# A change to a kernel

A Trainium2 kernel in Tile. Each change is traced through the code before it is run; then its result is given, and at the end why.

## The inputs

From the reference program:

~~~python
D_MODEL = 1024
BATCH = 1
SEQ = 1024
DEPTH = 1
DEC_BATCH = 8
DEC_SEQ = 8
PAST_LEN = 8192
PAGE_SIZE = 128
N_META = 16
CONV_W = 4
CHUNK = 64
LRU_W = 256
LRU_BLOCKS = 4
LRU_BD = LRU_W // LRU_BLOCKS
LRU_C = 8.0
ML_H = 4
ML_D = 96
ML_W = ML_H * ML_D
GLA_H = 4
GLA_DK = 48
GLA_DV = 96
GLA_KW = GLA_H * GLA_DK
GLA_VW = GLA_H * GLA_DV
GLA_RANK = 16
GLA_TAU = 16.0
MIX_W = LRU_W + ML_W + GLA_VW
IN_SIZES = (LRU_W, LRU_W, ML_W, ML_W, GLA_KW, GLA_KW, GLA_VW, GLA_VW, GLA_RANK)
D_IN = 2 * LRU_W + 2 * ML_W + 2 * GLA_KW + 2 * GLA_VW + GLA_RANK
D_FF = 2816
EPS = 1e-6
kernel_name = 'hymba_style_rglru_mlstm_gla_macaron_step'
_first_inputs = setup_inputs
_narrow_inputs = setup_inputs
~~~

The reference program's inputs, by name, type and shape:

~~~text
x_prompt: float32 [1, 1024, 1024]
x_sample: float32 [8, 8, 1024]
state_lru_h: float32 [1, 8, 256]
state_lru_conv: float32 [1, 8, 3, 256]
state_mlstm_C: float32 [1, 8, 4, 96, 96]
state_mlstm_n: float32 [1, 8, 4, 96]
state_mlstm_m: float32 [1, 8, 4]
state_mlstm_conv: float32 [1, 8, 3, 384]
state_gla_S: float32 [1, 8, 4, 48, 96]
meta_tokens: float32 [16, 1024]
ffn1_norm_g: float32 [1, 1024]
ffn1_w1: float32 [1, 1024, 2816]
ffn1_w3: float32 [1, 1024, 2816]
ffn1_w2: float32 [1, 2816, 1024]
mix_norm_g: float32 [1, 1024]
w_in: float32 [1, 1024, 2448]
lru_conv_w: float32 [1, 4, 256]
lru_conv_b: float32 [1, 256]
lru_wa: float32 [1, 4, 64, 64]
lru_ba: float32 [1, 256]
lru_wx: float32 [1, 4, 64, 64]
lru_bx: float32 [1, 256]
lru_lambda: float32 [1, 256]
ml_conv_w: float32 [1, 4, 384]
ml_conv_b: float32 [1, 384]
ml_wq: float32 [1, 4, 96, 96]
ml_wk: float32 [1, 4, 96, 96]
ml_wv: float32 [1, 4, 96, 96]
ml_w_if: float32 [1, 1152, 8]
ml_b_if: float32 [1, 8]
ml_norm_g: float32 [1, 384]
ml_skip: float32 [1, 384]
gla_w_up: float32 [1, 16, 192]
gla_b_up: float32 [1, 192]
gla_norm_g: float32 [1, 384]
w_out: float32 [1, 1024, 1024]
ffn2_norm_g: float32 [1, 1024]
ffn2_w1: float32 [1, 1024, 2816]
ffn2_w3: float32 [1, 1024, 2816]
ffn2_w2: float32 [1, 2816, 1024]
final_norm_g: float32 [1024]
~~~

## The kernel

This version passes the check below. Parts that the changes do not touch are left out, as marked.

~~~python
from contextlib import ExitStack
import concourse.bass as bass
import concourse.tile as tile
from concourse import mybir
from concourse._compat import with_exitstack
F32 = mybir.dt.float32
F32R = mybir.dt.float32r
BF16 = mybir.dt.bfloat16
I32 = mybir.dt.int32
AF = mybir.ActivationFunctionType
OP = mybir.AluOpType
AX = mybir.AxisListType
PSUM = bass.MemoryType.PSUM
# ... lines 14 to 16 left out
T = 1104
EPS = 1e-6
NB = [336, 384, 384]
OFF = [0, 336, 720]
CHUNKS = [[(0, 80), (80, 128), (208, 128)], [(0, 128), (128, 128), (256, 128)], [(0, 128), (128, 128), (256, 128)]]
NSEG = 8
GELU_C = 0.7978845608028654
BOOST = 2500
@with_exitstack
def tile_step(ctx, tc, A, O):
    nc = tc.nc
    V, S, G, PE = nc.vector, nc.scalar, nc.gpsimd, nc.tensor
    cst = ctx.enter_context(tc.tile_pool(name="cst", bufs=1))
# ... lines 30 to 43 stand in the diff
        G.affine_select(out, out, pattern=pattern, compare_op=op, fill=fill, base=base, channel_multiplier=cm)
    ident = C([128, 128], "ident")
    G.memset(ident, 1.0)
    sel(ident, [[1, 128]], OP.is_equal, 0, -1)
    ones = C([128, 128], "ones")
    G.memset(ones, 1.0)
    vs1 = C([8, 128], "vstage1")
    nc.scalar.dma_start(vs1, A["ffn1_norm_g"].rearrange("(k p) -> k p", p=128))
    vs = C([128, 128], "vstage")
    G.memset(vs, 0.0)
    row = {}
    r0 = 0
    for nm, k in (
        ("mix_norm_g", 8), ("ffn2_norm_g", 8), ("final_norm_g", 8),
        ("lru_conv_w", 8), ("lru_conv_b", 2), ("lru_ba", 2), ("lru_bx", 2), ("lru_lambda", 2),
        ("ml_conv_w", 12), ("ml_conv_b", 3), ("ml_skip", 3), ("ml_norm_g", 3), ("gla_norm_g", 3),
    ):
        nc.scalar.dma_start(vs[r0 : r0 + k, :], A[nm].rearrange("(k p) -> k p", p=128))
        row[nm] = r0
        r0 += k
    row["gla_b_up"] = r0
    nc.scalar.dma_start(
        vs[r0 : r0 + 2, :].rearrange("a (h c) -> a h c", h=2)[:, :, 0:48],
        A["gla_b_up"].rearrange("(a h c) -> a h c", a=2, h=2),
    )
    vec = C([128, 128], "vec")
    g1 = C([128, 8], "g1")
    def vc(nm, k=0, p=128):
        if nm == "ffn1_norm_g":
# ... lines 73 to 84 stand in the diff
    def rsq(tp, v, p, n, tag=""):
        y = tp.tile([128, 4], F32, tag="rsy" + tag, name="rsy")[:p, :n]
        a = tp.tile([128, 4], F32, tag="rsa" + tag, name="rsa")[:p, :n]
        V.tensor_scalar(a.bitcast(I32), v.bitcast(I32), 1, None, OP.arith_shift_right)
        V.tensor_scalar(y.bitcast(I32), a.bitcast(I32), -1.0, float(0x5F3759DF), OP.mult, OP.add)
        for _ in range(3):
            V.tensor_tensor(a, y, y, OP.mult)
# ... lines 92 to 104 stand in the diff
        if k == 0:
            sums[b] = tp.tile([128, 384], F32, tag="acc", name="acc", bufs=2)[:, :n]
            S.activation(sums[b], X[:, 0, :n], AF.Square)
        else:
            s = tp.tile([128, 384], F32, tag="sq", name="sq")[:, :n]
            S.activation(s, X[:, k, :n], AF.Square)
            V.tensor_tensor(sums[b], sums[b], s, OP.add)
# ... lines 112 to 118 stand in the diff
        if m0 < 128:
            V.memset(v, 1.0)
            V.tensor_scalar(v[:m0, :1], ss[:m0, :1], 1.0 / D, EPS, OP.mult, OP.add)
            V.tensor_scalar(v[:, 1:3], ss[:, 1:3], 1.0 / D, EPS, OP.mult, OP.add)
        else:
            V.tensor_scalar(v[:, :3], ss[:, :3], 1.0 / D, EPS, OP.mult, OP.add)
        return rsq(tp, v[:, :3], 128, 3)
# ... lines 126 to 132 stand in the diff
            PE.matmul(q[:, o : o + m], ones[:m, :], d[:m, :m], start=True, stop=True)
        rb[b] = big.tile([128, n], F32, tag=f"rb{b}", name=f"rb{b}")
        S.copy(rb[b], q[:, :n])
    rb = {}
    def wload(*parts):
        raw = wp.tile([128, 8, 128], F32, tag="raw", name="wraw")
        for c, w, src in parts:
            if src is None:
                G.memset(raw[:, :, c : c + w], 0.0)
            else:
                nc.sync.dma_start(raw[:, :, c : c + w], src)
        hi = wp.tile([128, 8, 128], F32R, tag="whi", name="whi")
        lo = wp.tile([128, 8, 128], F32R, tag="wlo", name="wlo")
        split(hi, lo, raw)
        return hi, lo
    def gemm3(p, w, x, ks, wsl, xsl):
        i, tot = 0, 3 * len(ks)
        for ww, xx in ((w[0], x[0]), (w[0], x[1]), (w[1], x[0])):
            for k in ks:
                PE.matmul(p, wsl(ww, k), xsl(xx, k), start=i == 0, stop=i == tot - 1)
                i += 1
    def ffn(tp, X, w1, w3, w2, done):
        GRP = 2
        w1r = w1.rearrange("(k p) f -> p k f", p=128)
        w3r = w3.rearrange("(k p) f -> p k f", p=128)
        for f0 in range(0, NFB, GRP):
            hs = {}
            for f in range(f0, f0 + GRP):
                u1 = wload((0, 128, w1r[:, :, f * 128 : f * 128 + 128]))
                u3 = wload((0, 128, w3r[:, :, f * 128 : f * 128 + 128]))
                for b in range(3):
                    n = NB[b]
                    p1, p3 = pa("p1"), pa("p3")
                    for p, u in ((p1, u1), (p3, u3)):
                        gemm3(p[:, :n], u, slots[b], range(8), lambda w, k: w[:, k, :], lambda x, k: x[:, k, :n])
                    t1 = tp.tile([128, 384], F32, tag="w0", name="t1")[:, :n]
                    t3 = tp.tile([128, 384], F32, tag="w1", name="t3")[:, :n]
                    h = tp.tile([128, 384], F32, tag="w2", name="h")[:, :n]
                    V.tensor_tensor(t1, p1[:, :n], rb[b], OP.mult)
                    S.activation(h, t1, AF.Tanh, scale=0.5)
                    V.tensor_tensor(t3, p3[:, :n], rb[b], OP.mult)
                    V.scalar_tensor_tensor(h, h, 1.0, t1, OP.add, OP.mult)
                    V.tensor_tensor(h, h, t3, OP.mult)
                    hh = tp.tile([128, 384], F32R, tag=f"hh{f - f0}{b}", name="hh", bufs=1)
                    hl = tp.tile([128, 384], F32R, tag=f"hl{f - f0}{b}", name="hl", bufs=1)
                    split(hh[:, :n], hl[:, :n], h)
                    hs[f - f0, b] = (hh, hl)
            u2 = [
                wload((0, 128, w2[f * 128 : f * 128 + 128, :].rearrange("p (k c) -> p k c", c=128)))
                for f in range(f0, f0 + GRP)
            ]
            for b in range(3):
                n = NB[b]
                for d in range(8):
                    p = py("p2")
                    i = 0
                    for g in range(GRP):
                        (wh, wl), (hh, hl) = u2[g], hs[g, b]
                        for w, x in ((wh, hh), (wh, hl), (wl, hh)):
                            PE.matmul(p[:, :n], w[:, d, :], x[:, :n], start=i == 0, stop=i == 3 * GRP - 1)
                            i += 1
# ... lines 194 to 216 stand in the diff
        2: [(1, 64, 128, 0), (2, 0, 32, 64)],
        3: [(2, 32, 64, 0), (2, 64, 128, 32)],
    }
    def kslots(h):
        return sorted({(kb, h - kb) for kb, *_ in PIECES[h]})
    def mix(ph):
        psum_phase(ph, "p2", 2, 0)
        pools = {
            k: ph.enter_context(tc.tile_pool(name="p2" + k, bufs=n, space=PSUM, reuse_waits="tile"))
            for k, n in (("m", 2), ("n", 1), ("g", 2), ("h", 1))
        }
# ... lines 228 to 239 stand in the diff
            return U([128, 388], "t", 4)[:, : 4 * e].rearrange("p (h e) -> p h e", h=4)
        def GT(p=128, n=384):
# ... lines 242 to 390 stand in the diff
            for nm, k in (("ur", 2), ("gr", 2), ("um", 3), ("qk", 4), ("v", 3), ("z", 3), ("g", 3))
        }
        def unit(nm, i):
            c0 = {"ur": 0, "gr": 256, "um": 512, "z": 896, "qk": 1280, "v": 1664, "g": 2048}[nm]
            if nm == "qk":
                c = c0 + 96 * i
                mid = wr[:, :, 2432:2448] if i == 2 else None
# ... lines 398 to 401 left out
            for b in range(3):
                n = NB[b]
                p = pa("pw")
                gemm3(p[:, :n], u, slots[b], range(8), lambda w, k: w[:, k, :], lambda x, k: x[:, k, :n])
                st = U([128, 384], "stg", 3)[:, :n]
                if nm == "qk" and i < 2:
                    V.scalar_tensor_tensor(st, p[:, :n], 48**-0.5, rb[b], OP.mult, OP.mult)
                else:
                    V.tensor_tensor(st, p[:, :n], rb[b], OP.mult)
                if nm == "z":
                    S.activation(st, st, AF.Tanh, scale=0.5)
# ... lines 413 to 462 left out
        def lru(b):
            n = NB[b]
            hs8 = U([128, 2, 8], "hs8", 1) if b == 0 else None
            for c in range(2):
                ur, gr = U([128, 3, 388], "um", 1)[:, 0, :], U([128, 384], "gr", 1)
# ... lines 468 to 514 left out
        def mprep(b):
            n = NB[b]
            um = U([128, 3, 388], "um", 1)
            for k in range(3):
                ext_load(b, um[:, k, :], "um", k, 2 + k)
            if b == 0:
                cm, rows = U([128, 3, 384], "cm", 1), row0
            else:
                cm = late(0)[:, 1152 * b - 1152 : 1152 * b].rearrange("p (k t) -> p k t", k=3)
                rows = late(1)[:, 1152 + 384 * b : 1536 + 384 * b]
# ... lines 525 to 531 left out
            if b == 0:
                u0 = U([128, 3, 80], "u0", 1)
# ... lines 534 to 574 left out
            for j, (o, m) in enumerate(CHUNKS[b]):
                d0 = rm0[:4, :] if m == 80 else ones[:4, :]
# ... lines 577 to 591 left out
            for j, (o, m) in enumerate(CHUNKS[b]):
# ... lines 593 to 600 left out
                else:
                    if j == 0:
                        mp = mcar
                    else:
                        c = 15 if (b == 0 and j == 1) else o - 1
                        mp = mm[:, c : c + 1]
# ... lines 607 to 611 left out
        def m1(b, j, prep):
            cm, rows, kTs, v1s = prep
# ... lines 614 to 644 left out
            P = U([128, 4, 128], "wP", 2)
# ... lines 646 to 656 left out
        def m2(b, j, x):
            cm, o, m, kT, v1, q, P, et = x
            num = T4(97)
            if m == 80:
# ... lines 661 to 668 left out
                ns = U([96, 8, 4], "ns", 1)
                for h in range(4):
# ... lines 671 to 683 left out
                    for s0, ns_ in ((0, 5), (5, 4)):
                        vx = U([128, 5, 97], "vx", 1)[:, :ns_]
# ... lines 686 to 725 left out
        def m3(b, j, x):
            cm, o, m, num, et = x
            dn = U([128, 4], "dn")[:m]
            V.scalar_tensor_tensor(dn, num[:m, :, 96], -1.0, num[:m, :, 96], OP.mult, OP.max)
            V.tensor_tensor(dn, dn, et[:m, 32:36], OP.max)
            V.reciprocal(dn, dn)
            sq = T4()
            S.activation(sq[:m], num[:m, :, 0:96], AF.Square)
            ss = U([128, 4], "ssm")[:m]
            V.tensor_reduce(ss, sq[:m], AX.X, OP.add)
            V.tensor_tensor(ss, ss, dn, OP.mult)
            V.scalar_tensor_tensor(ss, ss, 1.0 / 96.0, dn, OP.mult, OP.mult)
            V.tensor_scalar(ss, ss, EPS, None, OP.add)
            rr = rsq(mt, ss, m, 4, "m")
            V.tensor_tensor(rr, rr, dn, OP.mult)
            hn = sq
            for h in range(4):
                S.mul(hn[:m, h, :], num[:m, h, 0:96], rr[:, h : h + 1])
            z = U([128, 3, 128], "z", 1)
            nc.sync.dma_start(z[:, :, :m], zd["z"][:, :, OFF[b] + o : OFF[b] + o + m])
            y = TT().rearrange("p (k t) -> p k t", k=3)
            for k in range(3):
                S.mul(y[:, k, :m], cm[:, k, o : o + m], skh[:, k : k + 1])
            p = to_f(pn2, hn, m)
# ... lines 750 to 756 stand in the diff
                PE.transpose(pn[:4, 0:96], c1[:, :, 96], ident[:96, :96])
                nt = U([32, 128], "cst")
                S.copy(nt[:4, :96], pn[:4, 0:96])
                nc.scalar.dma_start(O["p_n"], nt[:4, :96])
        def to_f(pool, src, m):
            p = pool("pyT").rearrange("p (k t) -> p k t", k=4)
            s = src.rearrange("p h e -> p (h e)")
            for k in range(3):
                PE.transpose(p[:, k, :m], s[:m, k * 128 : k * 128 + 128], ident[:m, :m])
            return p
        def gprep(b):
            n = NB[b]
            alr = U([128, 384], "gr", 1)
            nc.sync.dma_start(alr[:, :n], zd["qk"][:, 2, OFF[b] : OFF[b] + n])
            bc = U([128, 2, 384], "bc", 1) if b == 0 else late(1)[:, 768 * b - 768 : 768 * b].rearrange("p (a t) -> p a t", a=2)
            for a in range(2):
                p = pg1("plg")
                PE.matmul(p[:, :n], wup[:, a, :], alr[:, :n], start=True, stop=True)
                mn, l = GT(128, n), GT(128, n)
                V.tensor_scalar(mn, p[:, :n], bup16[:, a : a + 1], 0.0, OP.add, OP.min)
                S.activation(l, p[:, :n], AF.Abs, scale=16.0, bias=vc("gla_b_up", a))
                S.activation(l, l, AF.Exp, scale=-1.0)
                S.activation(l, l, AF.Ln, bias=1.0)
                V.scalar_tensor_tensor(mn, l, -1.0 / 16.0, mn, OP.mult, OP.add)
                for o, m in CHUNKS[b]:
                    d0 = rm0 if m == 80 else ones
                    V.tensor_tensor_scan(bc[:, a, o : o + m], d0, mn[:, o : o + m], 0.0, OP.mult, OP.add)
            return bc
        def g1(b, j, bc):
            o, m = CHUNKS[b][j]
            to = OFF[b] + o
# ... lines 788 to 798 left out
            qb, at = qbd[(3 * b + j) % 2], ats[(3 * b + j) % 2]
# ... lines 800 to 806 left out
            def level(hs, lim):
                nb = lim // (2 * hs)
# ... lines 809 to 831 left out
            if m == 128:
# ... lines 833 to 856 left out
                for i in range(2):
                    r0, r1 = 64 * i, 64 * i + 33
# ... lines 859 to 915 left out
        def g2(b, j, x):
            to, m, bcc, at, v, qe, klT = x
# ... lines 918 to 937 left out
            else:
                el8 = U([128, 2, 8], "el8", 1)
                S.activation(el8, bcc[:, :, 23:80:8], AF.Exp)
                for a in range(2):
# ... lines 942 to 960 left out
                    for s0, n_ in ((0, 5), (5, 4)):
                        pc1 = pg1("pc1")[:, 0 : 96 * n_].rearrange("p (s e) -> p s e", e=96)
                        for i in range(2):
                            h = 2 * a + i
                            r = slice(64 * i, 64 * i + 64)
                            vx = U([128, 5, 97], "vx", 1)[:, :n_, 0:96]
# ... lines 967 to 971 left out
                            if s0 == 0:
                                S.copy(s1[r, a, i, :], pc1[r, 0, :])
# ... lines 974 to 979 left out
            return to, m, o_
        def g3(b, j, x):
            to, m, o_ = x
            sq = G4()
            S.activation(sq[:m], o_[:m], AF.Square)
            ss = U([128, 4], "ssg")[:m]
            V.tensor_reduce(ss, sq[:m], AX.X, OP.add)
            V.tensor_scalar(ss, ss, 1.0 / 96.0, EPS, OP.mult, OP.add)
            rr = rsq(mt, ss, m, 4, "g")
            on = sq
            for h in range(4):
                S.mul(on[:m, h, :], o_[:m, h, :], rr[:, h : h + 1])
            g = U([128, 3, 128], "g", 1)
            nc.sync.dma_start(g[:, :, :m], zd["g"][:, :, to : to + m])
# ... lines 994 to 1000 stand in the diff
                        nc.sync.dma_start(O["p_S"][2 * a + i], s1[64 * i : 64 * i + 48, a, i, :])
        for nm in ("ur", "gr", "um"):
            for i in range(zd[nm].shape[1]):
                unit(nm, i)
# ... lines 1005 to 1038 stand in the diff
            if b == 0:
                V.memset(ss, 1.0)
            for j, (o, m) in enumerate(CHUNKS[b]):
                xt = wp.tile([128, 1024], F32, tag="raw", name="xt")
                if b == 0 and j == 0:
                    nc.sync.dma_start(xt[0:16, :], A["meta_tokens"])
                    nc.sync.dma_start(xt[16:80, :], A["x_sample"])
                else:
                    s0 = OFF[b] + o - 80
                    nc.sync.dma_start(xt, A["x_prompt"][s0 : s0 + 128, :])
                for q in range(2):
                    p = pa("xps").rearrange("p (k t) -> p k t", k=4)
                    for k in range(4):
                        PE.transpose(p[:, k, :m], xt[:m, (4 * q + k) * 128 : (4 * q + k + 1) * 128], ident[:m, :m])
                    if q == 0:
                        S.copy(X[b][:, 4 * q : 4 * q + 4, o : o + m], p[:, :, :m])
                    else:
                        V.tensor_copy(X[b][:, 4 * q : 4 * q + 4, o : o + m], p[:, :, :m])
# ... lines 1057 to 1069 stand in the diff
            xsplit(X[b], b, k, "mix_norm_g")
            square(tp, X[b], b, k)
# ... lines 1072 to 1097 stand in the diff
            n = NB[b]
            square(tp, X[b], b, k)
            S.mul(X[b][:, k, :], X[b][:, k, :], vc("final_norm_g", k))
            if k < 7:
                return
            r = rstd(tp, b)
            for j, (o, m) in enumerate(CHUNKS[b]):
                yt = wp.tile([128, 1024], F32, tag="raw", name="yt")
                for q in range(2):
                    p = pa("yps").rearrange("p (k t) -> p k t", k=4)
                    for k in range(4):
                        PE.transpose(p[:m, k, :], X[b][:, 4 * q + k, o : o + m], ident)
                    y = yt[:m, q * 512 : q * 512 + 512].rearrange("p (k t) -> p k t", k=4)
                    if q:
                        V.tensor_scalar(y, p[:m], r[:m, j : j + 1], None, OP.mult)
                    else:
                        S.mul(y, p[:m], r[:m, j : j + 1])
                if b == 0 and j == 0:
                    nc.sync.dma_start(O["y_sample"], yt[16:80, :])
# ... lines 1117 to 1123 stand in the diff
    "w_in", "lru_conv_w", "lru_conv_b", "lru_wa", "lru_ba", "lru_wx", "lru_bx", "lru_lambda", "ml_conv_w",
    "ml_conv_b", "ml_wq", "ml_wk", "ml_wv", "ml_w_if", "ml_b_if", "ml_norm_g", "ml_skip", "gla_w_up", "gla_b_up",
    "gla_norm_g", "w_out", "ffn2_norm_g", "ffn2_w1", "ffn2_w3", "ffn2_w2", "final_norm_g",
]
_FLAT = {
    "x_prompt": (1024, 1024), "x_sample": (64, 1024), "state_lru_h": (8, 256), "state_lru_conv": (24, 256),
    "state_mlstm_C": (8, 4, 96, 96), "state_mlstm_n": (32, 96), "state_mlstm_m": (8, 4),
    "state_mlstm_conv": (24, 384), "state_gla_S": (8, 4, 48, 96), "meta_tokens": (16, 1024),
    "ffn1_norm_g": (1024,), "ffn1_w1": (1024, 2816), "ffn1_w3": (1024, 2816), "ffn1_w2": (2816, 1024),
    "mix_norm_g": (1024,), "w_in": (1024, 2448), "lru_conv_w": (1024,), "lru_conv_b": (256,),
    "lru_wa": (4, 64, 64), "lru_ba": (256,), "lru_wx": (4, 64, 64), "lru_bx": (256,), "lru_lambda": (256,),
    "ml_conv_w": (1536,), "ml_conv_b": (384,), "ml_wq": (4, 96, 96), "ml_wk": (4, 96, 96), "ml_wv": (4, 96, 96),
    "ml_w_if": (1152, 8), "ml_b_if": (8,), "ml_norm_g": (384,), "ml_skip": (384,), "gla_w_up": (16, 192),
    "gla_b_up": (192,), "gla_norm_g": (384,), "w_out": (1024, 1024), "ffn2_norm_g": (1024,),
    "ffn2_w1": (1024, 2816), "ffn2_w3": (1024, 2816), "ffn2_w2": (2816, 1024), "final_norm_g": (1024,),
# ... lines 1139 to 1160 left out
    for name, shape, _ in _OUTS:
# ... lines 1162 to 1166 left out
~~~

## The check

Each version is built for the chip and then run in the instruction-level simulator with its race detector on. The run must end, and the outputs must be finite and agree with the reference within bounds. A version can fail by a data race, a semaphore race, a deadlock, NaN or inf, wrong values, a read of memory that it has not written, or a refusal by the build. The simulator fills memory that was never written with NaN and refuses most reads of bytes that still belong to an earlier tile. Tile gives a tile its slot at its first write; tiles of one tag take their slots in the order in which the code first writes them, while other ready work may be reordered; a deadlock over slots is found when the kernel is built.

## Change 1, to the kernel above

~~~diff
--- before.py
+++ after.py
@@ -30,14 +30,17 @@
     big = ctx.enter_context(tc.tile_pool(name="big", bufs=1))
     wp = ctx.enter_context(tc.tile_pool(name="wp", bufs=3))
     psum = {}
-    def psum_phase(ph, name, na, ny):
+    def psum_phase(ph, name, na, ny, ns=1):
         psum["a"] = ph.enter_context(tc.tile_pool(name=name + "a", bufs=na, space=PSUM, reuse_waits="tile"))
         if ny:
             psum["y"] = ph.enter_context(tc.tile_pool(name=name + "y", bufs=ny, space=PSUM, reuse_waits="tile"))
+            psum["s"] = ph.enter_context(tc.tile_pool(name=name + "s", bufs=ns, space=PSUM, reuse_waits="tile"))
     def pa(name):
         return psum["a"].tile([128, 512], F32, tag="a", name=name)
     def py(name):
         return psum["y"].tile([128, 512], F32, tag="y", name=name)
+    def ps(name):
+        return psum["s"].tile([128, 512], F32, tag="s", name=name)
     def C(shape, name, dt=F32):
         return cst.tile(shape, dt, tag=name, name=name)
     def sel(out, pattern, op, base, cm, fill=0.0):
@@ -73,12 +76,14 @@
             return g1[:, k : k + 1]
         c = row[nm] + k
         return vec[0:p, c : c + 1]
+    def K(shape, name, dt=F32):
+        return cst.tile(shape, dt, tag=name, name=name)
     xdr = [tc.dram_tile([128, 8, 384], F32, name=f"xspill{b}") for b in range(3)]
     xdr2 = [tc.dram_tile([128, 8, 384], F32, name=f"xspill2_{b}") for b in range(3)]
-    yd = tc.dram_tile([128, 8, T], F32, name="ydram")
-    slots = {}
-    def slot(kind, b):
-        return big.tile([128, 8, NB[b]], F32R, tag=f"{kind}{b}", name=f"{kind}{b}")
+    yd = tc.dram_tile([128, 2, T], F32, name="ydram")
+    slots, ys = {}, {}
+    def slot(i):
+        return tuple(big.tile([128, 8, NB[i]], F32R, tag=f"{kind}{i}", name=f"{kind}{i}") for kind in ("sh", "sl"))
     def split(hi, lo, x):
         S.copy(hi, x)
         V.tensor_tensor(lo, x, hi.bitcast(F32), OP.subtract)
@@ -92,13 +97,15 @@
             V.scalar_tensor_tensor(a, a, -0.5, v, OP.mult, OP.mult)
             V.scalar_tensor_tensor(y, a, 1.5, y, OP.add, OP.mult)
         return y
-    def xsplit(X, b, k, gname):
+    def xsplit(X, b, k, gname, where=None):
         n = NB[b]
         if k == 0:
-            slots[b] = (slot("sh", b), slot("sl", b))
+            slots[b] = slot(b if where is None else where)
         hi, lo = slots[b]
-        S.mul(hi[:, k, :], X[:, k, :n], vc(gname, k))
-        V.scalar_tensor_tensor(lo[:, k, :], X[:, k, :n], vc(gname, k), hi[:, k, :].bitcast(F32), OP.mult, OP.subtract)
+        S.mul(hi[:, k, :n], X[:, k, :n], vc(gname, k))
+        V.scalar_tensor_tensor(
+            lo[:, k, :n], X[:, k, :n], vc(gname, k), hi[:, k, :n].bitcast(F32), OP.mult, OP.subtract
+        )
     sums = {}
     def square(tp, X, b, k):
         n = NB[b]
@@ -112,7 +119,7 @@
     def rstd(tp, b, ss=None):
         v = tp.tile([128, 4], F32, tag="rsv", name="rsv")
         if ss is None:
-            ss = py("ssp")
+            ss = ps("ssp")
             for j, (o, m) in enumerate(CHUNKS[b]):
                 PE.matmul(ss[:m, j : j + 1], sums[b][:, o : o + m], ones[:, :1], start=True, stop=True)
         m0 = CHUNKS[b][0][1]
@@ -126,7 +133,7 @@
     def rstd_bc(tp, b, ss=None):
         n = NB[b]
         y = rstd(tp, b, ss)
-        q = py("rbp")
+        q = ps("rbp")
         for j, (o, m) in enumerate(CHUNKS[b]):
             d = tp.tile([128, 128], F32, tag="dg", name="dg")
             V.tensor_scalar(d[:m, :m], ident[:m, :m], y[:m, j : j + 1], None, OP.mult)
@@ -194,23 +201,15 @@
                     V.scalar_tensor_tensor(X[b][:, d, :n], p[:, :n], 0.25, X[b][:, d, :n], OP.mult, OP.add)
                     if f0 + GRP == NFB:
                         done(b, d)
+            yield
     wo = A["w_out"].rearrange("(k p) f -> p k f", p=128)
-    def w_out(bs, out):
-        ys = {}
-        for b in bs:
-            n = NB[b]
-            ys[b] = (slot("sh", b), slot("sl", b))
-            for k in range(8):
-                t = wp.tile([128, 8, 128], F32, tag="raw", name="yraw").rearrange("p k c -> p (k c)")[:, :n]
-                nc.sync.dma_start(t, yd[:, k, OFF[b] : OFF[b] + n])
-                split(ys[b][0][:, k, :], ys[b][1][:, k, :], t)
+    def w_out(b, out):
+        n = NB[b]
         for d in range(8):
             u = wload((0, 128, wo[:, :, d * 128 : d * 128 + 128]))
-            for b in bs:
-                n = NB[b]
-                p = pa("pwo")
-                gemm3(p[:, :n], u, ys[b], range(8), lambda w, k: w[:, k, :], lambda x, k: x[:, k, :n])
-                out(b, d, p[:, :n])
+            p = pa("pwo")
+            gemm3(p[:, :n], u, ys[b], range(8), lambda w, k: w[:, k, :], lambda x, k: x[:, k, :n])
+            out(b, d, p[:, :n])
     PIECES = {
         0: [(0, 0, 96, 0)],
         1: [(0, 96, 128, 0), (1, 0, 64, 32)],
@@ -228,12 +227,11 @@
         def bank(k):
             return lambda name: pools[k].tile([128, 512], F32, tag=k, name=name)
         pm, pn2, pg1, pg2 = (bank(k) for k in "mngh")
-        mc = ph.enter_context(tc.tile_pool(name="mc", bufs=1, reuse_waits="tile"))
+        me = ph.enter_context(tc.tile_pool(name="me", bufs=1, reuse_waits="tile"))
         mt = ph.enter_context(tc.tile_pool(name="mt", bufs=2, reuse_waits="tile"))
-        def K(shape, name, dt=F32):
-            return mc.tile(shape, dt, tag=name, name=name)
         def U(shape, tag, bufs=None, dt=F32):
-            return mt.tile(shape, dt, tag=tag, name=tag, bufs=bufs)
+            pool = me if tag in ("stg", "um", "gr", "cm", "sm", "vx", "u0") else mt
+            return pool.tile(shape, dt, tag=tag, name=tag, bufs=bufs)
         def TT(p=128, n=384):
             return U([128, 388], "t", 4)[:p, :n]
         def T4(e=96):
@@ -242,149 +240,11 @@
             return U([128, 388], "tg", 3)[:p, :n]
         def G4(e=96):
             return U([128, 388], "tg", 3)[:, : 4 * e].rearrange("p (h e) -> p h e", h=4)
-        latet = {}
+        latet = []
         def late(i):
-            if i not in latet:
-                latet[i] = slot(("sh", "sl")[i], 2).rearrange("p k t -> p (k t)").bitcast(F32)
+            if not latet:
+                latet.extend(t.rearrange("p k t -> p (k t)").bitcast(F32) for t in slot(0))
             return latet[i]
-        identb = K([128, 128], "identb", BF16)
-        V.tensor_copy(identb, ident)
-        tmpm = TT(128, 128)
-        G.memset(tmpm, 0.0)
-        sel(tmpm, [[1, 128]], OP.is_ge, 0, -1, fill=1e30)
-        causal = K([128, 128], "causal", BF16)
-        V.tensor_copy(causal, tmpm)
-        sel(tmpm[:80, 16:80].rearrange("p (s r) -> p s r", r=8), [[-8, 8], [0, 8]], OP.is_ge, -16, 1, fill=1e30)
-        causal0 = K([128, 80], "causal0", BF16)
-        V.tensor_copy(causal0[:80], tmpm[:80, :80])
-        lev = {}
-        for hs in (16, 8, 4, 2, 1):
-            nb = 64 // hs
-            t = K([128, 64], f"lev{hs}")
-            G.memset(t, 1.0)
-            tv = t.rearrange("p (n r) -> p n r", r=hs)
-            sel(tv, [[-2 * hs, nb], [0, hs]], OP.is_ge, 0, 1)
-            sel(tv, [[2 * hs, nb], [0, hs]], OP.is_ge, hs, -1)
-            lev[hs] = t
-        lev0 = K([128, 10], "lev0")
-        G.memset(lev0, 1.0)
-        sel(lev0, [[-8, 10]], OP.is_equal, 0, 1)
-        sellast = K([128, 96], "sellast")
-        G.memset(sellast, 1.0)
-        sel(sellast, [[0, 96]], OP.is_equal, -127, 1)
-        segm = K([128, 9], "segm")
-        G.memset(segm, 1.0)
-        sel(segm[:, 0:1], [[0, 1]], OP.is_ge, 15, -1)
-        sel(segm[:, 1:9], [[-8, 8]], OP.is_ge, -16, 1)
-        sel(segm[:, 1:9], [[8, 8]], OP.is_ge, 23, -1)
-        lastm = K([128, 8], "lastm")
-        G.memset(lastm, 1.0)
-        sel(lastm, [[-8, 8]], OP.is_equal, -23, 1)
-        rm0 = K([128, 80], "rm0")
-        G.memset(rm0, 1.0)
-        G.memset(rm0[:, 0:80:8], 0.0)
-        G.memset(rm0[:, 8:9], 1.0)
-        ats = [K([128, 4, 128], f"at{i}") for i in range(2)]
-        qbd = [K([128, 2, 2, 128], f"qbd{i}") for i in range(2)]
-        row0 = K([128, 384], "rows")
-        c1 = K([96, 4, 97], "c1")
-        s1 = K([128, 2, 2, 96], "s1")
-        qxt = K([128, 8, 80], "qx")
-        mcar = K([4, 1], "mcar")
-        hcar = K([128, 2], "hcar")
-        for t in [row0, s1, qxt] + qbd + ats:
-            G.memset(t, 0.0)
-        rhsC = K([128, 3, 2, 104], "rhsC")
-        rhsU = K([128, 3, 2, 104], "rhsU")
-        wqS = K([128, 3, 2, 96], "wqS")
-        for t, nm in ((rhsC, "ml_wk"), (rhsU, "ml_wv"), (wqS, "ml_wq")):
-            G.memset(t, 0.0)
-            for h in range(4):
-                for kb, r0, r1, d0 in PIECES[h]:
-                    nc.scalar.dma_start(t[r0:r1, kb, h - kb, 0:96], A[nm][h, d0 : d0 + r1 - r0, :])
-        wif = U([96, 12, 8], "wif", 1)
-        nc.scalar.dma_start(wif, A["ml_w_if"].rearrange("(j p) c -> p j c", p=96))
-        pg = pm("pg")
-        wT = []
-        for nm in ("ml_wq", "ml_wk", "ml_wv"):
-            t = T4()[:96]
-            nc.scalar.dma_start(t, A[nm].rearrange("h d e -> d h e"))
-            p = pm("pwT")
-            for h in range(4):
-                PE.transpose(p[:96, h * 96 : h * 96 + 96], t[:, h, :], ident[:96, :96])
-            tt = T4()[:96]
-            S.copy(tt, p[:96, :384].rearrange("p (h e) -> p h e", h=4))
-            wT.append(tt)
-        V.tensor_scalar(rhsC[:, :, :, 0:96], rhsC[:, :, :, 0:96], 0.5, None, OP.mult)
-        V.tensor_scalar(wqS, wqS, 0.5 * 96**-0.5, None, OP.mult)
-        for h in range(4):
-            for kb, r0, r1, d0 in PIECES[h]:
-                c = kb * 16 + (h - kb) * 8
-                d1 = d0 + r1 - r0
-                PE.matmul(pg[r0:r1, c : c + 8], wT[0][:, h, d0:d1], wif[:, h, :], start=True, stop=False)
-                PE.matmul(pg[r0:r1, c : c + 8], wT[1][:, h, d0:d1], wif[:, 4 + h, :], start=False, stop=True)
-                PE.matmul(pg[r0:r1, 48 + c : 56 + c], wT[2][:, h, d0:d1], wif[:, 8 + h, :], start=True, stop=True)
-                V.tensor_scalar(rhsC[r0:r1, kb, h - kb, 96:104], pg[r0:r1, c : c + 8], 0.5, None, OP.mult)
-                V.tensor_copy(rhsU[r0:r1, kb, h - kb, 96:104], pg[r0:r1, 48 + c : 56 + c])
-        wa = K([128, 2, 128], "wa")
-        wx = K([128, 2, 128], "wx")
-        for t, nm in ((wa, "lru_wa"), (wx, "lru_wx")):
-            G.memset(t, 0.0)
-            for i in range(2):
-                nc.scalar.dma_start(
-                    t[64 * i : 64 * i + 64, :, 64 * i : 64 * i + 64],
-                    A[nm].rearrange("(c i) p q -> i p c q", i=2)[i],
-                )
-        wup = K([128, 2, 128], "wup")
-        G.memset(wup, 0.0)
-        for a in range(2):
-            nc.scalar.dma_start(
-                wup[48:64, a, :].rearrange("r (h c) -> r h c", h=2)[:, :, 0:48],
-                A["gla_w_up"][:, 96 * a : 96 * a + 96].rearrange("r (h c) -> r h c", h=2),
-            )
-        V.tensor_scalar(wup, wup, 1.0 / 16.0, None, OP.mult)
-        pc = K([128, 28], "pc")
-        r_ = row["lru_lambda"]
-        ax, ex, sp = pc[:, 0:2], pc[:, 2:4], pc[:, 4:6]
-        S.activation(ax, vec[:, r_ : r_ + 2], AF.Abs)
-        S.activation(ex, ax, AF.Exp, scale=-1.0)
-        S.activation(ex, ex, AF.Ln, bias=1.0)
-        V.tensor_scalar(ax, vec[:, r_ : r_ + 2], -1.0, 0.0, OP.mult, OP.max)
-        V.tensor_tensor(sp, ax, ex, OP.add)
-        sp2, spm4 = pc[:, 6:8], pc[:, 8:10]
-        V.tensor_scalar(sp2, sp, 2.0, None, OP.mult)
-        V.tensor_scalar(spm4, sp, -4.0, None, OP.mult)
-        def scaled(c, k, nm, f):
-            V.tensor_scalar(pc[:, c : c + k], vec[:, row[nm] : row[nm] + k], f, None, OP.mult)
-            return pc[:, c : c + k]
-        hba, hbx = scaled(10, 2, "lru_ba", 0.5), scaled(12, 2, "lru_bx", 0.5)
-        bup16 = scaled(14, 2, "gla_b_up", 1.0 / 16.0)
-        ngh, skh, glh = scaled(16, 3, "ml_norm_g", 0.5), scaled(19, 3, "ml_skip", 0.25), scaled(22, 3, "gla_norm_g", 0.5)
-        bif = K([128, 8], "bif")
-        a = A["ml_b_if"]
-        nc.scalar.dma_start(bif, bass.AP(tensor=a.tensor, offset=a.offset, ap=[[0, 128], [1, 8]]))
-        s24 = U([32, 640], "sm", 1)
-        nc.scalar.dma_start(s24[:24, 0:256], A["state_lru_conv"])
-        nc.scalar.dma_start(s24[:24, 256:640], A["state_mlstm_conv"])
-        cv = K([128, 5, 24], "cv")
-        p = pm("pcv")
-        for c in range(5):
-            PE.transpose(p[:, c * 24 : c * 24 + 24], s24[:24, c * 128 : c * 128 + 128], ident[:24, :24])
-        V.tensor_copy(cv, p[:, 0:120].rearrange("p (c j) -> p c j", c=5))
-        s32 = U([32, 384], "sm", 1)
-        nc.scalar.dma_start(s32[:8, 0:256], A["state_lru_h"])
-        nc.scalar.dma_start(s32[:, 256:352], A["state_mlstm_n"])
-        h0s = K([128, 2, 8], "h0s")
-        n0s = K([96, 8, 4], "n0s")
-        p = pm("pst")
-        for c in range(2):
-            PE.transpose(p[:, c * 8 : c * 8 + 8], s32[:8, c * 128 : c * 128 + 128], ident[:8, :8])
-        V.tensor_copy(h0s, p[:, 0:16].rearrange("p (c j) -> p c j", c=2))
-        p = pm("pst")
-        PE.transpose(p[:96, 0:32], s32[:, 256:352], ident[:32, :32])
-        V.tensor_copy(n0s, p[:96, 0:32].rearrange("p (s h) -> p s h", h=4))
-        m0s = K([4, 8], "m0s")
-        nc.scalar.dma_start(m0s, A["state_mlstm_m"].rearrange("s h -> h s"))
         wr = A["w_in"].rearrange("(k p) f -> p k f", p=128)
         zd = {
             nm: tc.dram_tile([128, k, T], F32, name="z_" + nm)
@@ -750,7 +610,7 @@
             for k in range(3):
                 V.scalar_tensor_tensor(y[:, k, :m], p[:, k, :m], ngh[:, k : k + 1], y[:, k, :m], OP.mult, OP.add)
             V.scalar_tensor_tensor(y[:, :, :m], z[:, :, :m], 1.0, y[:, :, :m], OP.add, OP.mult)
-            nc.sync.dma_start(yd[:, 2:5, OFF[b] + o : OFF[b] + o + m], y[:, :, :m])
+            split(ys[b][0][:, 2:5, o : o + m], ys[b][1][:, 2:5, o : o + m], y[:, :, :m])
             if b == 2 and j == 2:
                 nc.sync.dma_start(O["p_C"].rearrange("h d e -> d h e"), c1[:, :, 0:96])
                 pn = pn2("pn")
@@ -994,7 +854,8 @@
             p = to_f(pg2, on, m)
             y = GT().rearrange("p (k t) -> p k t", k=3)
             V.tensor_tensor(y[:, :, :m], g[:, :, :m], p[:, 0:3, :m], OP.mult)
-            nc.sync.dma_start(yd[:, 5:8, to : to + m], y[:, :, :m])
+            o = to - OFF[b]
+            split(ys[b][0][:, 5:8, o : o + m], ys[b][1][:, 5:8, o : o + m], y[:, :, :m])
             if b == 2 and j == 2:
                 for a in range(2):
                     for i in range(2):
@@ -1005,34 +866,48 @@
         for nm in ("qk", "v", "z", "g"):
             for i in range(zd[nm].shape[1]):
                 unit(nm, i)
-        with tc.high_priority(offset=BOOST):
-            for b in range(3):
-                lru(b)
-            prep = {}
-            x3 = None
-            for c in range(9):
-                b, j = divmod(c, 3)
-                if j == 0:
-                    prep[b] = (mprep(b), gprep(b))
-                mp, bc = prep[b]
-                xm, xg = m1(b, j, mp), g1(b, j, bc)
-                if x3:
-                    m3(*x3[0])
-                    g3(*x3[1])
-                x3 = (b, j, m2(b, j, xm)), (b, j, g2(b, j, xg))
-            m3(*x3[0])
-            g3(*x3[1])
         def out01(b, d, p):
             n = NB[b]
             x = U([128, 384], "stg", 3)[:, :n]
             nc.sync.dma_start(x, xdr[b][:, d, :n])
             V.tensor_tensor(x, x, p, OP.add)
             nc.sync.dma_start(xdr2[b][:, d, :n], x)
-        w_out([0, 1], out01)
+        def yslot(b):
+            n = NB[b]
+            ys[b] = slot((1, 2, 1)[b])
+            for k in range(2):
+                t = GT(128, n)
+                nc.sync.dma_start(t, yd[:, k, OFF[b] : OFF[b] + n])
+                split(ys[b][0][:, k, :n], ys[b][1][:, k, :n], t)
+        prep = {}
+        def fin(x):
+            b, j = x[0][:2]
+            if j == 0:
+                yslot(b)
+            m3(*x[0])
+            g3(*x[1])
+        x = None
+        for c in range(9):
+            with tc.high_priority(offset=BOOST):
+                b, j = divmod(c, 3)
+                if c == 0:
+                    for i in range(3):
+                        lru(i)
+                if j == 0:
+                    prep[b] = (mprep(b), gprep(b))
+                mp, bc = prep[b]
+                xm, xg = m1(b, j, mp), g1(b, j, bc)
+                if x:
+                    fin(x)
+                x = (b, j, m2(b, j, xm)), (b, j, g2(b, j, xg))
+            if c in (3, 6):
+                w_out(c // 3 - 1, out01)
+        with tc.high_priority(offset=BOOST):
+            fin(x)
     with ExitStack() as ph:
         xp = ph.enter_context(tc.tile_pool(name="x1", bufs=1))
         tp = ph.enter_context(tc.tile_pool(name="t1", bufs=2))
-        psum_phase(ph, "p1", 4, 4)
+        psum_phase(ph, "p1", 4, 3)
         X = [xp.tile([128, 8, NB[b]], F32, tag=f"x{b}", name=f"x{b}") for b in range(3)]
         for b in range(3):
             ss = tp.tile([128, 4], F32, tag="ss", name="ss")
@@ -1057,13 +932,13 @@
                 sq = wp.tile([128, 1024], F32, tag="whi", name="xsq")
                 S.activation(sq[:m], xt[:m], AF.Square, accum_out=ss[:m, j : j + 1])
             if b == 0:
-                pv = py("pv")
+                pv = ps("pv")
                 PE.transpose(pv[:, :8], vs1, ident[:8, :8])
                 V.tensor_copy(g1, pv[:, :8])
             for k in range(8):
                 xsplit(X[b], b, k, "ffn1_norm_g")
             rstd_bc(tp, b, ss)
-        pv = py("pv")
+        pv = ps("pv")
         PE.transpose(pv[:, :128], vs, ident)
         V.tensor_copy(vec, pv[:, :128])
         def done(b, k):
@@ -1072,26 +947,170 @@
             if k == 7:
                 nc.sync.dma_start(xdr[b][:, :, : NB[b]], X[b])
                 rstd_bc(tp, b)
-        ffn(tp, X, A["ffn1_w1"], A["ffn1_w3"], A["ffn1_w2"], done)
+        run = ffn(tp, X, A["ffn1_w1"], A["ffn1_w3"], A["ffn1_w2"], done)
+        next(run)
+        next(run)
+        def tmp(shape, tag="su"):
+            return tp.tile(shape, F32, tag=tag, name=tag, bufs=1)
+        identb = K([128, 128], "identb", BF16)
+        V.tensor_copy(identb, ident)
+        tmpm = tmp([128, 128])
+        G.memset(tmpm, 0.0)
+        sel(tmpm, [[1, 128]], OP.is_ge, 0, -1, fill=1e30)
+        causal = K([128, 128], "causal", BF16)
+        V.tensor_copy(causal, tmpm)
+        sel(tmpm[:80, 16:80].rearrange("p (s r) -> p s r", r=8), [[-8, 8], [0, 8]], OP.is_ge, -16, 1, fill=1e30)
+        causal0 = K([128, 80], "causal0", BF16)
+        V.tensor_copy(causal0[:80], tmpm[:80, :80])
+        lev = {}
+        for hs in (16, 8, 4, 2, 1):
+            nb = 64 // hs
+            t = K([128, 64], f"lev{hs}")
+            G.memset(t, 1.0)
+            tv = t.rearrange("p (n r) -> p n r", r=hs)
+            sel(tv, [[-2 * hs, nb], [0, hs]], OP.is_ge, 0, 1)
+            sel(tv, [[2 * hs, nb], [0, hs]], OP.is_ge, hs, -1)
+            lev[hs] = t
+        lev0 = K([128, 10], "lev0")
+        G.memset(lev0, 1.0)
+        sel(lev0, [[-8, 10]], OP.is_equal, 0, 1)
+        sellast = K([128, 96], "sellast")
+        G.memset(sellast, 1.0)
+        sel(sellast, [[0, 96]], OP.is_equal, -127, 1)
+        segm = K([128, 9], "segm")
+        G.memset(segm, 1.0)
+        sel(segm[:, 0:1], [[0, 1]], OP.is_ge, 15, -1)
+        sel(segm[:, 1:9], [[-8, 8]], OP.is_ge, -16, 1)
+        sel(segm[:, 1:9], [[8, 8]], OP.is_ge, 23, -1)
+        lastm = K([128, 8], "lastm")
+        G.memset(lastm, 1.0)
+        sel(lastm, [[-8, 8]], OP.is_equal, -23, 1)
+        rm0 = K([128, 80], "rm0")
+        G.memset(rm0, 1.0)
+        G.memset(rm0[:, 0:80:8], 0.0)
+        G.memset(rm0[:, 8:9], 1.0)
+        ats = [K([128, 4, 128], f"at{i}") for i in range(2)]
+        qbd = [K([128, 2, 2, 128], f"qbd{i}") for i in range(2)]
+        row0 = K([128, 384], "rows")
+        c1 = K([96, 4, 97], "c1")
+        s1 = K([128, 2, 2, 96], "s1")
+        qxt = K([128, 8, 80], "qx")
+        mcar = K([4, 1], "mcar")
+        hcar = K([128, 2], "hcar")
+        for t in [row0, s1, qxt] + qbd + ats:
+            G.memset(t, 0.0)
+        rhsC = K([128, 3, 2, 104], "rhsC")
+        rhsU = K([128, 3, 2, 104], "rhsU")
+        wqS = K([128, 3, 2, 96], "wqS")
+        for t, nm in ((rhsC, "ml_wk"), (rhsU, "ml_wv"), (wqS, "ml_wq")):
+            G.memset(t, 0.0)
+            for h in range(4):
+                for kb, r0, r1, d0 in PIECES[h]:
+                    nc.scalar.dma_start(t[r0:r1, kb, h - kb, 0:96], A[nm][h, d0 : d0 + r1 - r0, :])
+        wif = tmp([96, 12, 8], "wif")
+        nc.scalar.dma_start(wif, A["ml_w_if"].rearrange("(j p) c -> p j c", p=96))
+        wT = []
+        for nm in ("ml_wq", "ml_wk", "ml_wv"):
+            t = tmp([96, 4, 96], "wt")
+            nc.scalar.dma_start(t, A[nm].rearrange("h d e -> d h e"))
+            p = ps("pwT")
+            for h in range(4):
+                PE.transpose(p[:96, h * 96 : h * 96 + 96], t[:, h, :], ident[:96, :96])
+            tt = tmp([96, 4, 96], "wt")
+            S.copy(tt, p[:96, :384].rearrange("p (h e) -> p h e", h=4))
+            wT.append(tt)
+        pg = ps("pg")
+        V.tensor_scalar(rhsC[:, :, :, 0:96], rhsC[:, :, :, 0:96], 0.5, None, OP.mult)
+        V.tensor_scalar(wqS, wqS, 0.5 * 96**-0.5, None, OP.mult)
+        for h in range(4):
+            for kb, r0, r1, d0 in PIECES[h]:
+                c = kb * 16 + (h - kb) * 8
+                d1 = d0 + r1 - r0
+                PE.matmul(pg[r0:r1, c : c + 8], wT[0][:, h, d0:d1], wif[:, h, :], start=True, stop=False)
+                PE.matmul(pg[r0:r1, c : c + 8], wT[1][:, h, d0:d1], wif[:, 4 + h, :], start=False, stop=True)
+                PE.matmul(pg[r0:r1, 48 + c : 56 + c], wT[2][:, h, d0:d1], wif[:, 8 + h, :], start=True, stop=True)
+                V.tensor_scalar(rhsC[r0:r1, kb, h - kb, 96:104], pg[r0:r1, c : c + 8], 0.5, None, OP.mult)
+                V.tensor_copy(rhsU[r0:r1, kb, h - kb, 96:104], pg[r0:r1, 48 + c : 56 + c])
+        wa = K([128, 2, 128], "wa")
+        wx = K([128, 2, 128], "wx")
+        for t, nm in ((wa, "lru_wa"), (wx, "lru_wx")):
+            G.memset(t, 0.0)
+            for i in range(2):
+                nc.scalar.dma_start(
+                    t[64 * i : 64 * i + 64, :, 64 * i : 64 * i + 64],
+                    A[nm].rearrange("(c i) p q -> i p c q", i=2)[i],
+                )
+        wup = K([128, 2, 128], "wup")
+        G.memset(wup, 0.0)
+        for a in range(2):
+            nc.scalar.dma_start(
+                wup[48:64, a, :].rearrange("r (h c) -> r h c", h=2)[:, :, 0:48],
+                A["gla_w_up"][:, 96 * a : 96 * a + 96].rearrange("r (h c) -> r h c", h=2),
+            )
+        V.tensor_scalar(wup, wup, 1.0 / 16.0, None, OP.mult)
+        pc = K([128, 28], "pc")
+        r_ = row["lru_lambda"]
+        ax, ex, sp = pc[:, 0:2], pc[:, 2:4], pc[:, 4:6]
+        S.activation(ax, vec[:, r_ : r_ + 2], AF.Abs)
+        S.activation(ex, ax, AF.Exp, scale=-1.0)
+        S.activation(ex, ex, AF.Ln, bias=1.0)
+        V.tensor_scalar(ax, vec[:, r_ : r_ + 2], -1.0, 0.0, OP.mult, OP.max)
+        V.tensor_tensor(sp, ax, ex, OP.add)
+        sp2, spm4 = pc[:, 6:8], pc[:, 8:10]
+        V.tensor_scalar(sp2, sp, 2.0, None, OP.mult)
+        V.tensor_scalar(spm4, sp, -4.0, None, OP.mult)
+        def scaled(c, k, nm, f):
+            V.tensor_scalar(pc[:, c : c + k], vec[:, row[nm] : row[nm] + k], f, None, OP.mult)
+            return pc[:, c : c + k]
+        hba, hbx = scaled(10, 2, "lru_ba", 0.5), scaled(12, 2, "lru_bx", 0.5)
+        bup16 = scaled(14, 2, "gla_b_up", 1.0 / 16.0)
+        ngh, skh, glh = scaled(16, 3, "ml_norm_g", 0.5), scaled(19, 3, "ml_skip", 0.25), scaled(22, 3, "gla_norm_g", 0.5)
+        bif = K([128, 8], "bif")
+        a = A["ml_b_if"]
+        nc.scalar.dma_start(bif, bass.AP(tensor=a.tensor, offset=a.offset, ap=[[0, 128], [1, 8]]))
+        s24 = tmp([32, 640], "st")
+        nc.scalar.dma_start(s24[:24, 0:256], A["state_lru_conv"])
+        nc.scalar.dma_start(s24[:24, 256:640], A["state_mlstm_conv"])
+        cv = K([128, 5, 24], "cv")
+        p = ps("pcv")
+        for c in range(5):
+            PE.transpose(p[:, c * 24 : c * 24 + 24], s24[:24, c * 128 : c * 128 + 128], ident[:24, :24])
+        V.tensor_copy(cv, p[:, 0:120].rearrange("p (c j) -> p c j", c=5))
+        s32 = tmp([32, 384], "st")
+        nc.scalar.dma_start(s32[:8, 0:256], A["state_lru_h"])
+        nc.scalar.dma_start(s32[:, 256:352], A["state_mlstm_n"])
+        h0s = K([128, 2, 8], "h0s")
+        n0s = K([96, 8, 4], "n0s")
+        p = ps("pst")
+        for c in range(2):
+            PE.transpose(p[:, c * 8 : c * 8 + 8], s32[:8, c * 128 : c * 128 + 128], ident[:8, :8])
+        V.tensor_copy(h0s, p[:, 0:16].rearrange("p (c j) -> p c j", c=2))
+        p = ps("pst")
+        PE.transpose(p[:96, 0:32], s32[:, 256:352], ident[:32, :32])
+        V.tensor_copy(n0s, p[:96, 0:32].rearrange("p (s h) -> p s h", h=4))
+        m0s = K([4, 8], "m0s")
+        nc.scalar.dma_start(m0s, A["state_mlstm_m"].rearrange("s h -> h s"))
+        for _ in run:
+            pass
     with ExitStack() as ph:
         mix(ph)
     with ExitStack() as ph:
         xp = ph.enter_context(tc.tile_pool(name="x3", bufs=1, reuse_waits="tile"))
         tp = ph.enter_context(tc.tile_pool(name="t3", bufs=2, reuse_waits="tile"))
-        psum_phase(ph, "p3", 4, 4)
+        psum_phase(ph, "p3", 4, 3)
         X = [xp.tile([128, 8, NB[b]], F32, tag=f"x{b}", name=f"x{b}") for b in range(3)]
         for b in range(2):
             nc.sync.dma_start(X[b], xdr2[b][:, :, : NB[b]])
             for k in range(8):
-                xsplit(X[b], b, k, "ffn2_norm_g")
+                xsplit(X[b], b, k, "ffn2_norm_g", 2 * b)
                 square(tp, X[b], b, k)
             rstd_bc(tp, b)
         nc.sync.dma_start(X[2], xdr[2])
         def out2(b, d, p):
             V.tensor_tensor(X[2][:, d, :], X[2][:, d, :], p, OP.add)
-        w_out([2], out2)
+        w_out(2, out2)
         for k in range(8):
-            xsplit(X[2], 2, k, "ffn2_norm_g")
+            xsplit(X[2], 2, k, "ffn2_norm_g", 1)
             square(tp, X[2], 2, k)
         rstd_bc(tp, 2)
         def done(b, k):
@@ -1117,7 +1136,8 @@
                 else:
                     s0 = OFF[b] + o - 80
                     nc.sync.dma_start(O["y_prompt"][s0 : s0 + 128, :], yt)
-        ffn(tp, X, A["ffn2_w1"], A["ffn2_w3"], A["ffn2_w2"], done)
+        for _ in ffn(tp, X, A["ffn2_w1"], A["ffn2_w3"], A["ffn2_w2"], done):
+            pass
 _INS = [
     "x_prompt", "x_sample", "state_lru_h", "state_lru_conv", "state_mlstm_C", "state_mlstm_n", "state_mlstm_m",
     "state_mlstm_conv", "state_gla_S", "meta_tokens", "ffn1_norm_g", "ffn1_w1", "ffn1_w3", "ffn1_w2", "mix_norm_g",
~~~

### Trace

1. Hunks in order.
 - PSUM: `psum_phase` gains a pool "s" with one bank. `ps` serves `ssp`, `rbp`, `pv` and the setup tiles. Phases 1 and 3 pass `4, 3`.
 - `K` now allocates from `cst`, which lives for the whole kernel. `yd` shrinks to 2 blocks. `slot(i)` returns the sh/sl pair of place i.
 - `xsplit` takes `where` and writes `:n`. `rstd` and `rstd_bc` use `ps`. `ffn` yields after each group. `w_out` takes a single b and reads `ys[b]`.
 - `mix` loses pool `mc` and gains pool `me` (bufs 1). `late` uses `slot(0)`. The setup block leaves `mix`.
 - `m3` and `g3` split straight into `ys`. `yslot`, `fin` and the interleaved `w_out` are new.
 - Phase 1 runs two ffn groups, then the setup with `tmp` tiles (tags su, wif, wt, st, all bufs=1), then the rest of ffn.
 - Phase 3 maps blocks 0, 1, 2 to places 0, 2, 1.

2. PSUM banks. Phases 1 and 3: 4 + 3 + 1 = 8 banks of [128, 512] fp32, exactly 8. In mix, `psum_phase(ph, "p2", 2, 0)` has ny = 0, so no "s" pool is opened: 2 + 2 + 1 + 2 + 1 = 8. The count closes.

3. The ps ring. `ssp` is read by the `V.tensor_scalar` lines of `rstd` before `rbp` is first written, and `rbp` is released by `S.copy(rb[b], q[:, :n])`. In setup each `pwT` is released by its `S.copy`, and `pg = ps("pg")` is written only after the third one. `pcv` and `pst` follow `pg`. No holder of the one bank needs a later one, so this ring closes provided the matmuls into `pg` can run.

4. Can they run? `tmp` passes `bufs=1`, and the loop over three weights allocates `t = tmp([96, 4, 96], "wt")` and `tt = tmp([96, 4, 96], "wt")`. First writes on tag wt, in order: t(wq) by DMA, tt(wq) by `S.copy`, t(wk), tt(wk), t(wv), tt(wv).
 Trip 1: t(wq) holds the slot until its four transposes finish; `S.copy` then writes tt(wq), which is wT[0].
 Trip 2: the DMA into t(wk) needs that slot, hence the release of wT[0], hence all its readers.
 Those readers are `PE.matmul(pg[r0:r1, c : c + 8], wT[0][:, h, d0:d1], ...)` for h = 0 to 3.

5. Could every wT[0] reader be moved ahead of t(wk)? For h = 0 the second matmul reads wT[1] into the same columns, and `V.tensor_scalar(rhsC[...], pg[...])` reads the sum. The h = 1 matmul of wT[0] writes the same `pg` bank, which that Vector read must leave first under same-bank serialization. So wT[0] at h = 1 follows wT[1] at h = 0, which needs tt(wk), which needs t(wk), which needs wT[0] released. That is a cycle on every schedule. The removed code used `T4()` with four buffers: three kept tiles plus one staging tile. This is a deadlock if scheduling gets that far.

6. Does the SBUF layout exist at all? The persistent constants now sit beside the large phase-1 pools. Bytes per partition of the moved `K` tiles:
 - identb, causal, causal0, lev: 256 + 256 + 160 + 5×256 = 1952.
 - lev0, sellast, segm, lastm, rm0: 40 + 384 + 36 + 32 + 320 = 812, giving 2764.
 - at and qbd: 4 × 2048 = 8192, giving 10956.
 - rows 1536, c1 1552, s1 1536, qx 2560, mcar and hcar 12, giving 18152.
 - rhsC and rhsU 4992, wqS 2304, wa, wx and wup 3072, giving 28520.
 - pc 112, bif 32, cv 480, h0s 64, n0s 128, m0s 32, giving 29368.
 The older cst tiles are ident, ones, vstage1, vstage, vec at 512 each and g1 at 32: 2592. cst is 31960.

7. The other pools of phase 1:
 - big: sh and sl are 2 × 8 × 4 × 1104 = 70656, and rb is 4 × 1104 = 4416, giving 75072.
 - wp: raw, whi, wlo at 4096 each with three buffers is 36864.
 - x1: 8 × 4 × 1104 = 35328.
 - t1, old tags: acc 3072, sq 3072, w0 to w2 9216, hh/hl 12 × 1536 = 18432, dg 1024, the small rs and ss tiles 128, giving 34944.
 - t1, new tags: su 512, wif 384, wt 1536, st 32-row 640-column 2560, giving 4992. t1 is 39936.
 Sum: 31960 + 75072 + 36864 + 35328 + 39936 = 219160.

8. The Trainium skill's SBUF page gives 224 KiB active less 16 KiB of DMA descriptor scratch, about 208 KiB or 212992 bytes. The sum is 6168 bytes above it. Before the change the same phase needed 219160 − 29368 − 4992 = 184800, which fits. In mix the constants were already present, in `mc`, so that phase gained nothing from their move; the phase-1 peak is new.

9. Is phase 1 alone in this? Phase 3 has x3 35328 and t3 34944 with no setup tags: 31960 + 75072 + 36864 + 35328 + 34944 = 214168, above 212992 by 1176 even without padding. All five pools are open together in each phase: `cst`, `big` and `wp` enter the outer stack, and xp and tp the inner one. No pool is closed in between, so nothing can overlap.

10. Remaining places. ys: `ys[b] = slot((1, 2, 1)[b])`. Mix blocks 0 and 2 share place 1, and `w_out(0)` at c = 3 precedes `yslot(2)`, called by `fin` in trip 7. `w_out(1)` at c = 6 reads place 2 after `fin` for chunk 5, run in that trip. Blocks 2:5 and 5:8 come from m3 and g3, and 0:2 from `yslot`, so all eight are written. ys[2] stays in place 1 until `w_out(2, out2)`, before block 2's xsplit takes place 1. `late` takes place 0, of 384-wide use: NB[0] = 336 gives 2688 floats per tile; `late(1)` ends at 1536 + 768 = 2304 and `late(0)` at 2304, both inside.
 Phase 3 block 1 uses place 2 (384 wide) and block 2 place 1 (384 wide). These close.

11. Weighing. Two faults both stop the build. The space total exceeds the stated usable size by about 6 KiB in phase 1 and 1 KiB in phase 3. The single-slot wt ring is a certain cycle. Room for t1 must exist before its first tile is placed, which precedes the setup instructions, so the shortage is met first if the 208 KiB figure binds. If the builder allowed more space, the wt deadlock would be reported instead. The forecast is a refusal for lack of space.

Verdict before the run: the build refuses it (chance of passing: 2 in 100).

### Result

The version deadlocked.

~~~text
DeadlockException: Deadlock detected!
Tile st_1811 (needed by I-1812, InstDMACopy from kernel.py::1080) is waiting for a slot of tag 'st' (without tag= or offset=, a tile's tag is its name) of pool 't1' (bufs=1); all of that tag's slots are held by st_1800.
Tile wt_1715 (needed by I-1716, InstDMACopy from kernel.py::1015) is waiting for a slot of tag 'wt' (without tag= or offset=, a tile's tag is its name) of pool 't1' (bufs=1); all of that tag's slots are held by wt_1713.
Tile sl0_10799 (needed by I-10800, InstMemset from kernel.py::385) is waiting for a slot of tag 'sl0' (without tag= or offset=, a tile's tag is its name) of pool 'big' (bufs=1); all of that tag's slots are held by sl0_7042.
Tile acc_7321 (needed by I-7322, InstActivation from kernel.py::114) is waiting for a slot of tag 'acc' (without tag= or offset=, a tile's tag is its name) of pool 't1' (bufs=2); all of that tag's slots are held by acc_7045, acc_7184.
Tile sq_7359 (needed by I-7360, InstActivation from kernel.py::117) is waiting for a slot of tag 'sq' (without tag= or offset=, a tile's tag is its name) of pool 't1' (bufs=2); all of that tag's slots are held by sq_7333, sq_7346.
Tile pw_7541 (needed by I-7542, InstMatmult from kernel.py::159) is waiting for a slot of tag 'a' of pool 'p2a' (bufs=2); all of that tag's slots are held by pw_7485, pw_7513.
Tile whi_7751 (needed by I-7753, InstTensorCopy from kernel.py::88) is waiting for a slot of tag 'whi' (without tag= or offset=, a tile's tag is its name) of pool 'wp' (bufs=3); all of that tag's slots are held by whi_7481, whi_7571, whi_7661.
Tile wraw_8019 (needed by I-8020, InstDMACopy from kernel.py::150) is waiting for a slot of tag 'raw' of pool 'wp' (bufs=3); all of that tag's slots are held by wraw_7749, wraw_7839, wraw_7929.
If the tiles on a line above must be live at the same time, raise bufs= for their tag or give some of them another tag.
  line 1183, in kernel: with _tile.TileContext(nc, schedule_with_timeline_sim=True) as tc:
~~~

## Trying a fix

Steps 4 and 5 found this: `wt_1715`, a `wt` tile of `t1` with `bufs=1`, waits on `wt_1713`, a kept `wT` copy. The three copies need slots apart from the staging tile; `w0` to `w2` supply them without adding bytes.

~~~diff
--- before.py
+++ after.py
@@ -1017,5 +1017,5 @@
             for h in range(4):
                 PE.transpose(p[:96, h * 96 : h * 96 + 96], t[:, h, :], ident[:96, :96])
-            tt = tmp([96, 4, 96], "wt")
+            tt = tp.tile([96, 4, 96], F32, tag=f"w{len(wT)}", name="wT")
             S.copy(tt, p[:96, :384].rearrange("p (h e) -> p h e", h=4))
             wT.append(tt)
~~~

Staging tile `t` alone keeps tag `wt` and leaves after its four transposes. Each kept copy takes one of two 1536-byte slots of `w0`, `w1` or `w2`, which the resumed ffn gets back once the `pg` matmuls end; none of those need later ffn work. No byte is added. The space total of steps 7 to 9 stays the main risk; a fault in the interleaved mix phase is the lesser one. Chance of passing: 72 in 100.

The patched version passed the check.

The run confirms the cure and shows no space refusal; the patched version was not run on a chip. "The three copies need slots apart from the staging tile" is too strong: each copy could share a slot with its own `t`, read out by then. Given up: while a copy lives, the resumed ffn has one slot of that tag instead of two. The wait on `st` ended without an edit.

## Why change 1 failed

A slot frees only after its tile's last use, and tiles that must be live at the same time cannot share one slot. That follows from the tag and slot rules of the check and from the `pg` loop, where the later readers of `wT[0]` wait for a product that reads `wT[1]`.

On a chip. The build stops while the instructions are being ordered, so no program exists and nothing reaches a chip.

The trace in hindsight. Steps 4 and 5 found the real cause. Step 8 misdirected the forecast: it took "about 208 KiB or 212992 bytes" as the builder's hard limit, and step 11 then put the shortage first, though hedged with "if the 208 KiB figure binds".

The addition for phase 1 recounts to 219160 bytes. Step 9 is 32 bytes too high: it carries the two `ss` slots of phase 1 into phase 3, whose code makes no tile of that tag. So t3 is 34912, the total is 214136, and it lies 1144 above 212992, not 1176. The patched version reuses slots that were already counted, keeps both totals and builds. So 212992 was not the limit applied, and the alleged space fault is none. The totals lie above the SBUF page's approximate 208 KiB but under its 224 KiB active size (229376). No printed line sets the builder's budget, so the overflow should have ranked below the cycle that step 5 called certain on every schedule.

The trace also did not follow the cycle on to `pcv` and the `st` tag. With `pg` never written, `pcv` behind it in the one-bank tag "s" likely stalled, and `s24` kept the slot that `s32` needs. The passing run, with `st` unchanged, bears out that this was a follower.

To carry over. When tiles move to a tag with fewer buffers, count those that must be live at the same time; each needs a slot of its own. Tiles kept in a list and read after the loop are such tiles where a reader of an earlier one waits for a later one. Slots of an existing tag of the same size can serve, if the kept tiles' readers need nothing that waits for those slots. Rank a proven slot cycle above a space overrun measured against an approximate limit.
